# A change to a kernel

A Trainium2 kernel in raw Bass. Each change is traced through the code before it is run; then its result is given, and at the end why.

## The inputs

From the reference program:

~~~python
D_MODEL = 1024
BATCH = 1
SEQ = 256
DEPTH = 1
CHUNK = 64
MIX_WIDTH = D_MODEL
CONV_WIDTH = MIX_WIDTH // 2
CONV_KSIZE = 31
RW_WIDTH = MIX_WIDTH - CONV_WIDTH
RW_HEAD_DIM = 64
RW_HEADS = RW_WIDTH // RW_HEAD_DIM
LORA_W = 64
LORA_A = 64
LORA_G = 128
RW_PROJ = 3 * RW_WIDTH + LORA_W + LORA_A + LORA_G
IN_PROJ = 2 * CONV_WIDTH + RW_PROJ
PEER_HEADS = 8
PEER_NKEYS = 128
PEER_TOPK = 16
PEER_QDIM = 256
PEER_N_EXPERTS = PEER_NKEYS * PEER_NKEYS
PEER_TOKEN_BLOCK = 128
ALPHA = (2.0 * DEPTH) ** 0.25
BETA = (8.0 * DEPTH) ** -0.25
LN_EPS = 1e-5
GN_EPS = 64e-5
MEM_LEN = 256
HEAD_DIM = 64
EPS = 1e-6
CONV_CH = D_MODEL // 4
MOBA_WIDTH = D_MODEL // 2
N_MOBA_HEADS = MOBA_WIDTH // HEAD_DIM
GLA_WIDTH = D_MODEL // 4
N_GLA_HEADS = 4
GLA_DV = GLA_WIDTH // N_GLA_HEADS
GLA_DK = GLA_DV // 2
GLA_KEY_WIDTH = N_GLA_HEADS * GLA_DK
GLA_GATE_RANK = 16
GLA_GATE_NORMALIZER = 16.0
GLA_CHUNK = 64
MOBA_BLOCK = 256
MOBA_TOPK = 3
MOBA_QCHUNK = 32
CONV_K = 3
N_XATTN_HEADS = 4
def setup_inputs(seed=0):
    out = dict(first_inputs(seed))
    for name, value in second_inputs(seed + 1).items():
        if name != "x":
            out[name + "_2"] = value
    return out
def setup_inputs(seed=0):
    import zlib
    import numpy as np
    out = dict(_drawn_inputs(seed))
    spreads = {}
    factors = {'cond_b': 3.762,
     'conv_b': 6.8,
     'conv_ln_g': 8.0,
     'conv_ln_b': 8.0,
     'rw_w2': 8.0,
     'rw_a0': 8.0,
     'rw_kk': 8.0,
     'rw_ka': 7.241,
     'rw_rk': 3.635,
     'rw_lnx_g': 8.0,
     'rw_lnx_b': 8.0,
     'sc_conv_b_2': 6.086,
     'gla_b_gate_2': 8.0,
     'gla_norm_g_2': 3.992,
     'norm_xattn_g_2': 8.0,
     'norm_mem_g_2': 7.272,
     'ffn_conv_b_2': 23.459,
     'norm_ffn_g_2': 8.0}
    for name, (base, spread) in spreads.items():
        noise = np.random.default_rng([zlib.crc32(name.encode()), seed]).standard_normal(out[name].shape)
        drawn = base * np.exp(spread * noise) if base else spread * noise
        out[name] = __import__('jax').numpy.asarray(drawn.astype(out[name].dtype))
    for name, factor in factors.items():
        out[name] = (out[name] * factor).astype(out[name].dtype)
    return out
~~~

## The kernel

This version passes the check below. Parts that the changes do not touch are left out, as marked.

~~~python
from contextlib import ExitStack
import math
import concourse.bass as bass
from concourse import mybir
F32 = mybir.dt.float32
U32 = mybir.dt.uint32
F32R = mybir.dt.float32r
ALU = mybir.AluOpType
ACT = mybir.ActivationFunctionType
AX = mybir.AxisListType.X
P = 128
SEQ = 256
D = 1024
# ... lines 14 to 24 left out
PEER_H = 8
TOPK = 16
# ... lines 27 to 38 left out
LAST = SEQ // P * PEER_H - 1
# ... lines 40 to 115 left out
HELD_FROM = {("query", 1, 0): ("h2_P", 0), ("y2", 0, 0): ("h2_P", 1)}
HELD_UNTIL = {("mem_T", 0, 0): ("h2_P", 0), ("mix_T", 0, 0): ("h2_P", 1)}
def assign_banks():
    bank_of, before = {}, {}
    job_in, kept, turn = [None] * BANKS, set(), 0
    for job, _ in JOBS:
# ... lines 122 to 124 left out
        if job in HELD_FROM:
            rows = HELD_FROM[job]
# ... lines 127 to 129 left out
            bank_of[rows], before[rows] = b, (job_in[b], job_in[b + 1])
            job_in[b] = job_in[b + 1] = rows
# ... lines 132 to 158 left out
for _tile in RAW_TILES:
    RAW_AT.append((COLS, sum(n for _, n in _tile)))
# ... lines 161 to 163 left out
def weight_blocks():
    blocks = [(("cond", 2), 0, ("mod", 2)), (("cond", 0), 1, ("mod", 0)), (("cond", 3), 2, ("mod", 3)),
# ... lines 166 to 168 left out
              (("cond", 5), 2, ("mod", 5)), (("held", "rows"), 0, ("mix_T", 1, 1)), (("cond", 6), 1, ("mod", 6)),
# ... lines 170 to 184 left out
def block_kernel(nc, A, out):
    ctx = ExitStack()
    with ctx:
        sems, counts = {}, {}
        def sem(name):
            if name not in sems:
                sems[name] = ctx.enter_context(nc.semaphore(name))
            return sems[name]
# ... lines 193 to 196 left out
        emptied = {"act": sem("emptied_by_act"), "dve": sem("emptied_by_dve"), "dots": sem("u_free")}
# ... lines 198 to 202 left out
        for t in range(NT):
            turn["h2_P", t] = ("dots", (t + 1) * PEER_H * TOPK)
# ... lines 205 to 229 left out
        iota = sb("iota", [P, TOPK])
# ... lines 231 to 233 left out
        keep_mu = sb("keep_mu", [P, 14])
        keep_ka = sb("keep_ka", [P, 4])
        eps = sb("eps", [P, 4])
        st = sb("st", [P, 64])
        mem_kv = sb("mem_kv", [P, 4 * SEQ])
        m_k, m_v = (mem_kv[:, 2 * SEQ * i:2 * SEQ * (i + 1)].rearrange("p (a b) -> p a b", a=2) for i in range(2))
        silu_c = mem_kv[:, :].rearrange("p (k t) -> p k t", t=P)
        ARENA = 28160
        arena = sb("arena", [P, ARENA])
        arena_at = nc.sbuf_base - 4 * ARENA
        def at(off, *shape):
            v = arena[:, off:off + math.prod(shape)]
            if len(shape) == 2:
                v = v.rearrange("p (a b) -> p a b", b=shape[1])
            elif len(shape) == 3:
                v = v.rearrange("p (a b c) -> p a b c", b=shape[1], c=shape[2])
            elif len(shape) == 4:
                v = v.rearrange("p (a b c d) -> p a b c d", b=shape[1], c=shape[2], d=shape[3])
            return v
        sig_w, cum, rate_a, kk = (at(1024 * i, NPAIR, SEQ) for i in range(4))
        pairs = at(0, NHEAD, 4, P)
        rw = at(4096, 14, SEQ)
        r_, k_, v_ = rw[:, 0:4, :], rw[:, 4:8, :], rw[:, 8:12, :]
        inv, invT = at(4096, NHEAD, P), at(6144, NHEAD, P)
        gate_g = at(7680, NPAIR, SEQ)
        kr = at(8704, NPAIR, NT, 2, P)
        bd, kd = at(10752, NPAIR, SEQ), at(11776, NPAIR, SEQ)
        v_t = at(12800, NT, RW_W)
        km = at(13824, NT, NHEAD, 2, HD)
        bend_t, kend_t = at(15872, NT, RW_W), at(16896, NT, RW_W)
        T0 = 17920
        off_t = at(T0, 2, NHEAD, P)
        inv_w = at(T0 + 2048, NHEAD, P)
        wu = at(T0 + 3072, NT, 2, NHEAD, HD)
        rdw = at(T0 + 5120, NT, NPAIR, P)
        phi = at(T0 + 6144, 2, NPAIR, P)
        psi = at(T0 + 7168, 3, NPAIR, P)
        y_rw = at(26624, NPAIR, SEQ)
        state = at(T0, 2, NPAIR, P)
        u_pad = at(T0, 4, CONV_K - 1 + SEQ)
        conv = at(T0 + 1144, 4, SEQ)
        conv_t = at(T0 + 2168, 4, SEQ)
        conv_r = at(T0 + 3192, SEQ)
        taps = at(15872, 2, 2, SEQ)
        tmp = at(T0 + 3448, NPAIR, SEQ)
        grow = at(T0 + 4472, NPAIR, SEQ)
        kend, bend = at(T0 + 5496, NPAIR, SEQ), at(T0 + 6520, NPAIR, SEQ)
        raw, raw_c = at(T0 + 3448, 5, P), at(T0 + 4088, P)
        cond_b = at(27648, 512)[0:12, :]
        xn = at(12800, NT, D)
        chunk_decay = st[:, 32:48].rearrange("p (a b) -> p a b", b=NCH)
        hi_h1, lo_h1 = (parts(f"{n}_h1", arena_at + 4 * off, KD, SEQ) for n, off in (("hi", 25464), ("lo", 10752)))
        hi_in = [parts(f"hi_in_{i}", arena_at + 4 * off, KD, 2 * P) for i, off in enumerate((0, 2048, 8704))]
        ln1_g, ln1_b = at(18688, D), at(19712, D)
        h2 = at(24832, NT, D)
        y_sq, y_rs = at(8704, NPAIR, SEQ), at(9728, NPAIR, SEQ)
        gate1, shift2, scale2, gate2 = (ring[:, 0, i * D:(i + 1) * D] for i in range(4))
        keysT = ring[:, 2, 0:2 * PEER_H * P].rearrange("p (a b) -> p a b", b=P)
        q_of = ring[:, 2, 2 * PEER_H * P:2 * PEER_H * P + 4 * SEQ].rearrange("p (a b c) -> p a b c", a=2, b=2)
        memx = ring[:, 2, 0:NT * D].rearrange("p (a b) -> p a b", b=D)
        memT = ring[:, 2, NT * D:].rearrange("p (a b) -> p a b", b=SEQ)
        s12 = at(0, NT * PEER_H + 1, 2 * NKEYS)
        u_rows, v_rows = at(4352, 8, D), at(12544, 8, D)
        diag = at(20736, 2, 8, P)
        xn1, y_dve = at(0, NT, D), at(2048, D)
        ln2_g, ln2_b = (hT[:, 4 * i:4 * i + 4, :].rearrange("p a b -> p (a b)") for i in range(2))
        TK = 23808
        tk = at(TK, 2, NKEYS)
        cand = at(TK + 256, TOPK, TOPK)
        hit = at(TK + 512, 2, TOPK, TOPK)
        SM = 22784
        best = at(SM, 2, TOPK)
        best_i = at(SM + 32, 2 * TOPK).bitcast(U32).rearrange("p (a b) -> p a b", b=TOPK)
        best_f = at(SM + 64, 2, TOPK)
        sc = at(SM + 96, TOPK)
        sc_i = at(SM + 112, TOPK).bitcast(U32)
        half_i = at(SM + 128, 2 * TOPK).bitcast(U32).rearrange("p (a b) -> p a b", b=TOPK)
        half_f = at(SM + 160, 2, TOPK)
        picked = at(SM + 192, 2, TOPK)
        gate_e = at(SM + 224, TOPK)
# ... lines 314 to 320 stand in the diff
        cpad = at(1024, 2, 2 + SEQ)
        q2, k2 = at(1544, 4, SEQ), at(2568, 4, SEQ)
        v2 = at(3592, NT, 512)
        gqk, gq, gk, gv = at(4616, 2, SEQ), at(4616, SEQ), at(4872, SEQ), at(5128, NT, SEQ)
        go, glr = at(5640, 2, SEQ), at(6152, SEQ)
        sc2, pT2 = at(6408, NHEAD, 3 * P), at(9480, NHEAD, 3 * P)
        y2T = at(12552, KD, SEQ)
        lo_y2, hi_y2 = (parts(f"{n}_y2", arena_at + 4 * off, KD, SEQ) for n, off in (("lo", 12552), ("hi", 1544)))
        hi_out = [parts(f"hi_out_{i}", arena_at + 4 * off, KD, 512) for i, off in enumerate((19808, 23904))]
        G0 = 14600
        g_b, g_e, g_i, g_l = (at(G0 + 256 * i, SEQ) for i in range(4))
        qd, kdd, kend2 = (at(G0 + 1024 + 256 * i, SEQ) for i in range(3))
        kend2_t = at(G0 + 1792, NT, P)
        g_at = at(G0 + 2048, 4, NT, P)
        g_s = at(G0 + 3072, 3, SEQ)
        g_u = at(G0 + 3840, SEQ)
        g_o, g_q = at(G0 + 4096, 2, SEQ), at(G0 + 4608, 2, SEQ)
        hi_proj = parts("hi_proj", arena_at + 4 * 19808, 3, KD, 2 * P)
        hi_lr = parts("hi_lr", arena_at + 4 * 28000, KD, 16)
        xn2 = at(20480, NT, D)
        xq = at(0, 2, SEQ)
        xs, xsT = at(512, 4, 2, SEQ), at(2560, 4, 2, SEQ)
        xoT = at(4608, 2, SEQ)
        ffT = at(0, FF_PAIRS, SEQ)
        ff_u = at(5632, 4, 2, SEQ)
        hi_w = parts("hi_w", arena_at + 4 * 7680, 4, 2 * KD, P)
        hi_down = parts("hi_down", arena_at + 4 * 7680, 8, D)
        hi_ff, lo_ff = (parts(f"{n}_ff", arena_at + 4 * off, FF_PAIRS, SEQ) for n, off in (("hi", 15872), ("lo", 0)))
        hi_h = parts("hi_h", arena_at + 4 * 25952, KD, SEQ)
        top, total = at(28128, NHEAD, NT), at(28144, NHEAD, NT)
        fin_g = at(22528, D)
        fin = at(23552, NT, D)
        def down_part(kt):
            return (2 * (FF_PAIRS - 4) + kt) % 8
        def source(kind, *i):
            def cols(w, a, b):
                return w.rearrange("(k p) n -> p k n", p=P)[:, :, a:b]
            def slot_cols(s, n):
                return ring[:, s, 0:KD * n].rearrange("p (k n) -> p k n", n=n)
            if kind == "cond":
                return lambda s: [(slot_cols(s, 512), cols(A["cond_w"], 512 * i[0], 512 * i[0] + 512))]
            if kind in ("w_in", "w_in_2"):
                w = A[kind] if kind == "w_in" else A[kind][0]
                a, b = 512 * i[0], min(512 * i[0] + 512, 2816 if kind == "w_in" else 3072)
                return lambda s: [(slot_cols(s, b - a), cols(w, a, b))]
            if kind == "w_lr":
                return lambda s: [(slot_cols(s, 16), cols(A["w_in_2"][0], 3072, 3088)),
                                  (ring[0:16, s, 128:256], A["gla_w_gate_2"][0])]
            if kind == "lora":
                return lambda s: [(ring[0:64, s, 0:512], A["rw_w2"]), (ring[64:128, s, 0:512], A["rw_a2"]),
                                  (ring[:, s, 512:1024], A["rw_g2"])]
            if kind == "w_out":
                return lambda s: [(ring[:, s, :].rearrange("p (k n) -> p k n", n=D),
                                   A["w_out"].rearrange("(k p) n -> p k n", p=P)[:, 4 * i[0]:4 * i[0] + 4, :])]
            if kind == "w_out_2":
                return lambda s: [(slot_cols(s, 512), cols(A["w_out_2"][0], 512 * i[0], 512 * i[0] + 512))]
            if kind == "wq":
                return lambda s: [(slot_cols(s, 512), cols(A["peer_wq"], 512 * i[0], 512 * i[0] + 512))]
            if kind == "held":
                return lambda s: []
            if kind == "mem":
                return lambda s: [(memx, A["mem_2"][0].rearrange("(t p) d -> p t d", p=P))]
            if kind == "keys":
                return lambda s: [(ring[:, s, 1024 * e:1024 * e + 1024].rearrange("p (h d) -> p h d", d=P),
                                   A[n].rearrange("h n d -> n h d")) for e, n in enumerate(("peer_k1", "peer_k2"))]
            if kind == "wkv":
                return lambda s: [(slot_cols(s, 512), cols(A["xattn_wkv_2"][0], 0, 512))]
            if kind == "wq_2":
                return lambda s: [(slot_cols(s, 256), cols(A["xattn_wq_2"][0], 0, 256))]
            if kind == "wo_2":
                return lambda s: [(ring[:, s, 0:2 * D].rearrange("p (k n) -> p k n", n=D),
                                   A["xattn_wo_2"][0].rearrange("(k p) n -> p k n", p=P))]
            if kind == "up":
                a, b = 256 * i[0], min(256 * i[0] + 256, FF)
                return lambda s: [(ring[:, s, :].rearrange("p (k g n) -> p k g n", g=2, n=256)[:, :, g, 0:b - a],
                                   cols(A["ffn_w_up_2"][0], g * FF + a, g * FF + b)) for g in range(2)]
            if kind == "down":
                w, a, b = A["ffn_w_down_2"][0], 512 * i[0], min(512 * i[0] + 512, FF)
                n = (b - a) // P
                got = [(lambda s: (ring[:, s, 0:n * D].rearrange("p (k n) -> p k n", n=D),
# ... lines 401 to 407 left out
        for name, s, _ in BLOCKS:
# ... lines 409 to 423 left out
        def loaded(eng, *name):
            s, n, _ = place[name]
# ... lines 426 to 440 left out
        def _(sp):
            for t in range(NT):
                sp.dma_start(x[:, t, :], A["x"][0, t * P:(t + 1) * P, :]).then_inc(sem(f"x_in_{t}"), 16)
# ... lines 444 to 448 left out
                    if last_job is not None:
                        computed(sp, *last_job)
                    else:
                        sp.wait_ge(down_used, 4 * (last[1] + 1))
                before[s] = (name, free_after)
                if name == ("w_lr",):
                    sp.wait_ge(sem("v_in_7"), 2 * NT * PEER_H * 16)
                for dst, src in loads:
                    sp.dma_start(dst, src).then_inc(slot_in[s], 16)
            for t in range(NT):
                sp.wait_ge(sem("out_ready"), t + 1)
                sp.dma_start(out[0, t * P:(t + 1) * P, :], fin[:, t, :]).then_inc(sem("out_done"), 16)
            sp.wait_ge(sem("out_done"), 16 * NT)
        @block.gpsimd
        def _(pool):
            take_step, signal, settled = own_steps(pool, sem("pool_steps"))
            g = nc.gpsimd
            def step(ins):
                take_step(ins)
                settled()
            signal(g.memset(ones[:, :], 1.0), sem("ones_ready"))
            settled()
            step(g.memset(ident[:, :], 0.0))
            signal(g.affine_select(out=ident[:, :], in_=ident[:, :], pattern=[[-1, P]], compare_op=ALU.not_equal, fill=1.0,
                                   base=0, channel_multiplier=1), sem("ident_ready"))
            settled()
            for i, value in enumerate((LN_EPS, GN_EPS, RMS_EPS, 1.0)):
                last = g.memset(eps[:, i:i + 1], value)
                step(last) if i < 3 else signal(last, sem("eps_ready"))
            settled()
            for e in (3, 4):
                signal(g.memset(raw[:, e, :], 0.0), sem("raw_zero"))
                settled()
            step(g.memset(u_pad[:, :, 0:CONV_K - 1], 0.0))
            step(g.memset(zeros[:, :], 0.0))
            step(g.memset(mean_all[:, :], 1.0 / CONV_W))
            step(g.memset(same_head[:, :], 0.0))
            step(g.memset(mean_head[:, :], 0.0))
            for e in range(2):
                h = slice(HD * e, HD * e + HD)
                step(g.memset(same_head[h, h], 1.0))
                step(g.memset(mean_head[h, h], 1.0 / HD))
            step(g.memset(restart[:, :], 1.0))
            step(g.memset(restart[:, 0:SEQ:CHUNK], 0.0))
            for i in range(2):
                step(g.affine_select(out=earlier[:, i, :], in_=same_head[:, :], pattern=[[1, P]], compare_op=ALU.is_ge,
                                     fill=0.0, base=i - 1, channel_multiplier=-1))
            step(g.memset(level[:, :, :], 0.0))
            for i in range(6):
                b = 2 ** i
                v = level[:, i, :].rearrange("p (n e j) -> p n e j", e=2, j=b)[:, :, 1, :]
                step(g.memset(v, 1.0))
                step(g.affine_select(out=v, in_=v, pattern=[[-2 * b, P // (2 * b)], [0, b]], compare_op=ALU.is_ge, fill=0.0,
                                     base=0, channel_multiplier=1))
                step(g.affine_select(out=v, in_=v, pattern=[[2 * b, P // (2 * b)], [0, b]], compare_op=ALU.is_ge, fill=0.0,
                                     base=b - 1, channel_multiplier=-1))
            for i, back in enumerate((0, -P, 0)):
                v = alibi[:, i * P:(i + 1) * P]
                step(g.iota(v, pattern=[[1, P]], base=back, channel_multiplier=-1, allow_small_or_imprecise_dtypes=True))
                if back == 0:
                    step(g.affine_select(out=v, in_=v, pattern=[[-1, P]], compare_op=ALU.is_ge, fill=-1e30, base=0,
                                         channel_multiplier=1))
            step(g.iota(iota[:, :], pattern=[[1, TOPK]], base=0, channel_multiplier=0, allow_small_or_imprecise_dtypes=True))
            step(g.memset(gla_same[:, :], 0.0))
            for h in range(4):
                last = g.memset(gla_same[32 * h:32 * h + 32, HD * h:HD * h + HD], 1.0)
                step(last) if h < 3 else signal(last, consts_ready)
            pool.wait_ge(sem("first_tap"), 1)
            for k in range(1, CONV_K):
                pool.wait_ge(sem("tap_ready"), k)
                signal(g.tensor_tensor(conv[:, 2:4, :], conv[:, 2:4, :], taps[:, k % 2, :, :], ALU.add), sem("taps_added"))
                settled()
            pool.wait_ge(sem("y_conv_ready"), 4)
            for t in range(NT):
                pool.wait_ge(sem("pairs_ready"), t + 1)
                for i, b in enumerate((2, 4, 8, 16, 32)):
                    if i >= 2:
                        computed(pool, "inv_w", t, b // 4, 1)
                    elif t:
                        computed(pool, "inv_w", t - 1, 16 * 2 ** i, 1)
# ... lines 529 to 558 stand in the diff
        @block.tensor
        def _(pe):
            state_of = {"n": 0}
            def early(*name):
                was_emptied(pe, *JOB_BEFORE[name])
                return bank(*name)
            def begin(*name):
                n = number[name]
                assert n == state_of["n"], (name, JOBS[state_of["n"]])
                state_of["n"] += 1
                if JOB_BEFORE[name]:
                    was_emptied(pe, *JOB_BEFORE[name])
                return bank(*name)
            def done(ins):
                ins.then_inc(mm_done, 1)
            mm = nc.tensor.matmul
            def weights(n, *name):
                return slot(*name)[:, 0:KD * n].rearrange("p (k n) -> p k n", n=n)
            def project_T(b, w, tiles, src, width=P):
                for i, f in enumerate(tiles):
                    for k in range(KD):
                        last = mm(b[0:width, i * SEQ:(i + 1) * SEQ], w[:, k, f * P:f * P + width], src[:, k, :],
                                  start=(k == 0), stop=(k == KD - 1))
                return last
            def project(b, w, src, t, n0, n1, at_col=0):
                for k in range(w.shape[1]):
                    last = mm(b[:, at_col:at_col + n1 - n0], src[:, k, t * P:(t + 1) * P], w[:, k, n0:n1],
                              start=(k == 0), stop=(k == w.shape[1] - 1))
                return last
            def transposes(b, tiles):
                for i, v in enumerate(tiles):
                    last = nc.tensor.transpose(b[0:v.shape[1], i * P:i * P + v.shape[0]], v, ident[0:v.shape[0], 0:v.shape[0]])
                return last
            pe.wait_ge(sem("ident_ready"), 1)
            pe.wait_ge(sem("c_in"), 16)
            done(nc.tensor.transpose(begin("c_T")[:, 0:KD], raw_c[0:KD, :], ident[0:KD, 0:KD]))
            def modulation(i):
                b = begin("mod", i)
                w = weights(512, "cond", i)
                mm(b, ident[0:12, i:i + 1].to_broadcast([12, P]), cond_b, start=True, stop=False)
                n = WEIGHED.get(i, 0)
                if n < KD:
                    loaded(pe, "cond", i)
                for k in range(n, KD):
                    last = mm(b, silu_c[:, k, :], w[:, k, :], start=False, stop=(n == 0 and k == KD - 1))
                if n:
                    pe.wait_ge(sem("mod_weighed"), list(WEIGHED).index(i) + 1)
                    last = mm(b, ones[:, :], w[:, 0, :], start=False, stop=True)
                done(last)
            def input_T(i):
                was_emptied(pe, "mod", i)
                pe.wait_ge(sem("h_ready"), i + 1)
                for t in range(NT):
                    b = begin("x_T", t, i)
                    done(transposes(b, [xn[:, t, (4 * i + q) * P:(4 * i + q + 1) * P] for q in range(4)]))
            was_emptied(pe, "c_T")
            pe.wait_ge(sem("cond_b_in"), 16)
            pe.wait_ge(sem("ones_ready"), 1)
            for i in (2, 0, 3):
                modulation(i)
            input_T(0)
            modulation(1)
            input_T(1)
            was_emptied(pe, "x_T", 1, 1)
            def products(out_, stationary, moving, first, last):
                (sh, sl), (mh, ml) = stationary, moving
                mm(out_, sh, mh, start=first, stop=False)
                mm(out_, sh, ml, start=False, stop=False)
                return mm(out_, sl, mh, start=False, stop=last)
            def split_in(kind, i):
                b = begin(kind, i)
                p = SPLIT_IN.index((kind, i))
                pe.wait_ge(sem("in_split"), p + 1)
                hi, lo = hi_in[p % 3], in_columns(low, kind, i)[0]
                for e in range(2):
                    f = slice(e * P, (e + 1) * P)
                    for k in range(KD):
                        last = products(b[:, e * SEQ:(e + 1) * SEQ], (hi[:, k, f], lo[:, k, f]), (hi_h1[:, k, :], lo_h1[:, k, :]),
                                        k == 0, k == KD - 1)
                done(last)
# ... lines 639 to 878 left out
            for t in range(NT):
# ... lines 880 to 884 left out
                for what, h in FIRST_SCORES:
                    if (what, h, t) == ("query", 1, 0):
                        place_h2(0)
                    query(h, t) if what == "query" else scores(h, t)
            fill = level[:, 0:4, :].rearrange("p a b -> p (a b)")
            def sum_v(n, acc, between=None):
                for r in range(2):
                    first = V_ON_DVE if isinstance(n, int) and (n, r) == (LAST, 1) else 0
                    for j in range(first, 8):
                        pe.wait_ge(sem(f"v_in_{j}"), n * 32 + 16 * (r + 1))
                        if j % 4 == 0 or j == first:
                            pe.wait_ge(sem("diag_ready"), n * 4 + (2 * r + j // 4 + 1))
                        for i in range(2):
                            last = mm(acc[i], diag[:, r, j, :], v_rows[:, j, i * 512:(i + 1) * 512], start=False, stop=False)
                        last.then_inc(sem("v_free"), 1)
# ... lines 900 to 930 left out
            for t in range(NT):
# ... lines 932 to 940 left out
                with pe.Fori(2 if t == 0 else t * PEER_H + 1, PEER_H if t == 0 else LAST) as n:
                    sum_v(n, acc)
                if t:
                    sum_v(LAST, acc)
# ... lines 945 to 1115 left out
        def _(act):
# ... lines 1117 to 1135 left out
            act.dma_start(raw_c[0:KD, :], A["c"].rearrange("a (k p) -> (a k) p", p=P)).then_inc(sem("c_in"), 16)
            act.dma_start(cond_b, A["cond_b"].rearrange("(a b) -> a b", b=512)).then_inc(sem("cond_b_in"), 16)
            loads = {}
            for e, tile in enumerate(RAW_TILES):
                at_ = 0
                for name, n in tile:
                    if name == "gla_norm_g_2":
                        for q in range(2):
                            loads.setdefault(e, []).append((raw[at_:at_ + 1, e, HD * q:HD * q + HD], A[name]))
                    elif name in ("ffn_a", "ffn_g"):
                        f0, full = (0 if name == "ffn_a" else FF), FF // P
                        for q in range(4):
                            src = A["ffn_conv_b_2"][0] if q == 0 else A["ffn_conv_w_2"][0, q - 1]
# ... lines 1149 to 1152 left out
                    else:
                        flat = A[name]
# ... lines 1155 to 1295 left out
            for dst, name in ((ln1_g, "ln1_g"), (ln1_b, "ln1_b")):
                act.dma_start(dst, A[name].partition_broadcast(P)).then_inc(sem("rows_in"), 16)
# ... lines 1298 to 1327 left out
            def activate(n, between=None):
                for r in range(2):
                    act.wait_ge(sem("u_free"), n * 16 + 8 * (r + 1))
# ... lines 1331 to 1333 left out
                    if not isinstance(n, int) or n * 2 + r > 1:
                        act.wait_ge(sem("v_free"), n * 16 + 8 * (r - 1))
# ... lines 1336 to 1338 left out
                    if r == 0 and not (isinstance(n, int) and n == LAST):
# ... lines 1340 to 1355 left out
            for what, h in FIRST_SCORES:
                query(h, 0) if what == "query" else scores(h, 0)
                if (what, h) == ("query", 1):
                    soft(1)
                elif (what, h) == ("scores", 1):
                    std(1, 0)
            input_T(1)
            for what, h in FIRST_SCORES:
                query(h, 1) if what == "query" else scores(h, 1)
# ... lines 1365 to 1367 left out
            for dst, name in ((ln2_g, "ln2_g"), (ln2_b, "ln2_b")):
                act.dma_start(dst, A[name].partition_broadcast(P)).then_inc(sem("rows2_in"), 16)
# ... lines 1370 to 1384 left out
            for t in range(NT):
# ... lines 1386 to 1389 left out
                with act.Fori(2 if t == 0 else t * PEER_H + 1, PEER_H if t == 0 else LAST) as n:
                    activate(n)
            activate(LAST)
# ... lines 1393 to 1513 left out
            act.dma_start(fin_g, A["final_norm_g_2"].partition_broadcast(P)).then_inc(sem("fin_g_in"), 16)
# ... lines 1515 to 1548 left out
        def _(dve):
# ... lines 1550 to 1620 left out
            def in_low(p):
                (w, _), (dst, _) = in_columns(slot, *SPLIT_IN[p]), in_columns(low, *SPLIT_IN[p])
# ... lines 1623 to 1824 left out
            def pick(m, done_before):
# ... lines 1826 to 1832 left out
                s(v.tensor_copy(tk.rearrange("p a b -> p (a b)"), s12[:, bass.ds(m, 1), :].rearrange("p a b -> p (a b)")))
# ... lines 1834 to 1847 left out
                s(v.tensor_tensor(cand, best[:, 0, :].unsqueeze(2).to_broadcast([P, TOPK, TOPK]),
                                  best[:, 1, :].unsqueeze(1).to_broadcast([P, TOPK, TOPK]), ALU.add))
# ... lines 1850 to 1864 left out
                s(v.tensor_scalar(half_i[:, 1, :], sc_i, TOPK - 1, None, ALU.bitwise_and))
# ... lines 1866 to 1868 left out
                s(v.tensor_tensor(hit, half_f.unsqueeze(3).to_broadcast([P, 2, TOPK, TOPK]),
                                  iota[:, :].unsqueeze(1).unsqueeze(1).to_broadcast([P, 2, TOPK, TOPK]), ALU.is_equal))
                w()
                s(v.tensor_tensor(hit, hit, best_f.unsqueeze(2).to_broadcast([P, 2, TOPK, TOPK]), ALU.mult))
# ... lines 1873 to 1875 left out
                v.scalar_tensor_tensor(out=experts[:, bass.ds(m * TOPK, TOPK)], in0=picked[:, 0, :], scalar=float(NKEYS),
                                       in1=picked[:, 1, :], op0=ALU.mult, op1=ALU.add).then_inc(sem("experts_ready"), 1)
# ... lines 1878 to 1880 left out
                s(v.tensor_scalar(gates[:, bass.ds(m * TOPK, TOPK)], gate_e, st[:, 51:52], None, ALU.mult))
                w()
                assert n[0] == HEAD_STEPS, n[0]
            def dots(n, t, between=None, after=None):
                if isinstance(n, int) and n % PEER_H == 0:
                    dve.wait_ge(sem("h2_placed"), t + 1)
                for r in range(2):
                    for j in range(8):
                        dve.wait_ge(sem(f"u_in_{j}"), n * 32 + 16 * (r + 1))
                        ins = v.scalar_tensor_tensor(out=u_rows[:, j, :], in0=u_rows[:, j, :], scalar=1.0, in1=h2_banks[t],
                                                     op0=ALU.mult, op1=ALU.mult, accum_out=z[:, r, j:j + 1])
                        ins.then_inc(sem("u_free"), 1)
                    dve.wait_ge(sem("gelu_ready"), n * 2 + (r + 1))
                    v.tensor_tensor(aw[:, r, :], gz[:, r, :], gates[:, bass.ds(n * TOPK + 8 * r, 8)], ALU.mult
                                    ).then_inc(sem("weights_ready"), 1)
                    if r == 0 and not (isinstance(n, int) and n == LAST):
# ... lines 1897 to 1921 left out
            with dve.Fori(PEER_H + 1, LAST) as n:
                dots(n, 1)
            dots(LAST, 1)
# ... lines 1925 to 1929 left out
            dve.wait_ge(sem("weights_ready"), 2 * LAST + 2)
            for j in range(V_ON_DVE):
                dve.wait_ge(sem(f"v_in_{j}"), LAST * 32 + 32)
                if j == 0:
                    step(v.tensor_scalar(y_dve, v_rows[:, j, :], aw[:, 1, j:j + 1], None, ALU.mult))
                else:
                    step(v.scalar_tensor_tensor(out=y_dve, in0=v_rows[:, j, :], scalar=aw[:, 1, j:j + 1], in1=y_dve, op0=ALU.mult,
# ... lines 1937 to 1959 left out
            def residual(name, *tiles):
                for job, _ in JOBS:
# ... lines 1962 to 1973 left out
            def proj_low(p):
                (w, _), (dst, _) = proj_columns(slot, PROJ[p]), proj_columns(low, PROJ[p])
# ... lines 1976 to 2143 left out
_INS = ["x", "c", "cond_w", "cond_b", "w_in", "mu_shift", "conv_w", "conv_b", "conv_ln_g", "conv_ln_b", "rw_w0", "rw_w2",
        "rw_a0", "rw_a2", "rw_g2", "rw_kk", "rw_ka", "rw_rk", "rw_lnx_g", "rw_lnx_b", "w_out", "ln1_g", "ln1_b", "peer_wq",
        "peer_k1", "peer_k2", "peer_u", "peer_v", "ln2_g", "ln2_b", "mem_2", "norm_mix_g_2", "w_in_2", "sc_conv_w_2",
# ... lines 2147 to 2163 left out
~~~

## The check

Each version is built for the chip and then run in the instruction-level simulator with its race detector on. The run must end, and the outputs must be finite and agree with the reference within bounds. A version can fail by a data race, a semaphore race, a deadlock, NaN or inf, wrong values, a read of memory that it has not written, or a refusal by the build. The simulator fills memory that was never written with NaN and refuses most reads of bytes that still belong to an earlier tile.

## Change 1, to the kernel above

~~~diff
--- before.py
+++ after.py
@@ -314,7 +314,7 @@
         z = at(SM + 240, 2, 8)
         gz = at(SM + 256, 2, 8)
         aw = at(SM + 272, 2, 8)
-        stage = at(SM + 864, 2 * TOPK).bitcast(U32).rearrange("p (a b) -> p a b", b=TOPK)
+        stage = at(SM + 864, 2 * TOPK).bitcast(U32)
         experts = at(SM + 304, (NT * PEER_H + 1) * TOPK).bitcast(U32)
         gates = at(SM + 592, (NT * PEER_H + 1) * TOPK)
         cb, ch2 = at(0, 2, SEQ), at(512, 2, SEQ)
@@ -529,30 +529,28 @@
                     signal(g.tensor_tensor(off_t[:, i % 2, :, :], pairs[:, :, 0, :],
                                            level[:, i + 1, :].unsqueeze(1).to_broadcast([P, NHEAD, P]), ALU.mult),
                            sem("off_ready"))
-            def copy_rows(n):
-                pool.wait_ge(sem("experts_ready"), n + 1)
-                g.tensor_copy(stage[:, n % 2, :], experts[:, n * TOPK:(n + 1) * TOPK]).then_inc(sem("staged"), 1)
-            def gather(n):
-                pool.wait_ge(sem("staged"), n + 1)
-                for r in range(2):
-                    left = (2 * n + r - 1) * 8
-                    for j in range(8):
-                        if left >= 0:
-                            pool.wait_ge(sem("u_free"), left + j + 1)
-                        row = stage[:, n % 2, 8 * r + j:8 * r + j + 1]
-                        g.indirect_dma_start(u_rows[:, j, :], None, A["peer_u"], bass.IndirectOffsetOnAxis(ap=row, axis=0)
-                                             ).then_inc(sem(f"u_in_{j}"), 16)
-                    for j in range(8):
-                        if left >= 0:
-                            pool.wait_ge(sem("v_free"), left + j + 1)
-                        row = stage[:, n % 2, 8 * r + j:8 * r + j + 1]
-                        g.indirect_dma_start(v_rows[:, j, :], None, A["peer_v"], bass.IndirectOffsetOnAxis(ap=row, axis=0)
-                                             ).then_inc(sem(f"v_in_{j}"), 16)
-                        if (r, j) == (1, 3) and n < LAST:
-                            copy_rows(n + 1)
-            copy_rows(0)
-            for n in range(LAST + 1):
-                gather(n)
+            def row_of(i):
+                n, q = divmod(i, 4 * 8)
+                return n, q // 16, q // 8 % 2, q % 8
+            def copy_row(i):
+                n, r, _, j = row_of(i)
+                if i % (4 * 8) == 0:
+                    pool.wait_ge(sem("experts_ready"), n + 1)
+                g.tensor_copy(stage[:, i % 32:i % 32 + 1], experts[:, n * TOPK + 8 * r + j:n * TOPK + 8 * r + j + 1]
+                              ).then_inc(sem("staged"), 1)
+            for i in range(8):
+                copy_row(i)
+            for i in range(4 * 8 * (LAST + 1)):
+                n, r, of_v, j = row_of(i)
+                left = (2 * n + r - 1) * 8
+                rows, table, what = (v_rows, "peer_v", "v") if of_v else (u_rows, "peer_u", "u")
+                if left >= 0:
+                    pool.wait_ge(sem(f"{what}_free"), left + j + 1)
+                pool.wait_ge(sem("staged"), i + 1)
+                g.indirect_dma_start(rows[:, j, :], None, A[table], bass.IndirectOffsetOnAxis(ap=stage[:, i % 32:i % 32 + 1], axis=0)
+                                     ).then_inc(sem(f"{what}_in_{j}"), 16)
+                if i + 8 < 4 * 8 * (LAST + 1):
+                    copy_row(i + 8)
             pool.wait_ge(sem("out2_high"), 1)
             w, dst = (m("w_out_2", 0).rearrange("p (k n) -> p k n", n=512) for m in (slot, low))
             signal(g.tensor_tensor(dst, w, hi_out[0][:, :, :], ALU.subtract), sem("out2_split_0"))
~~~

### Trace

1. The diff, hunk by hunk.
   - `stage` stays at SM+864 with 32 words, as U32, but becomes flat `[P, 32]` instead of `[P, 2, 16]`.
   - `copy_rows` and `gather` are replaced by `row_of`, `copy_row` and one loop of 4*8*16 = 512 gathers.
   - Each gather has its own one-column copy into slot `i % 32`, made 8 gathers ahead.
   - `staged` now counts 512 copies instead of 16. The waits on `experts_ready`, `u_free` and `v_free`, and the increments of `u_in_j` and `v_in_j`, move into the new loop.

2. Space and shape. SM = 22784, so `stage` covers 23648 to 23680. `gates` covers SM+592 for 17*16 = 272 words, ending at 23648. `tk` starts at 23808. The range is unchanged and touches neither neighbour. Both `stage[:, i % 32:i % 32 + 1]` and the `experts` slice are `[P, 1]`, U32 and in SBUF, so the GpSimd copy is legal. The offset operand was `[P, 1]` before and remains so. Expert numbers are below 128*128 = 16384, exact even through an fp32 datapath.

3. Does `row_of` keep the gather order and semaphore counts?
   - i=0 gives (0,0,0,0), the first u row. i=8 gives (0,0,1,0), v round 0. i=16 gives (0,1,0,0), u round 1. i=31 gives (0,1,1,7).
   - i=260 gives n=8, q=4: r=0, u, j=4. i=511 gives n=15, r=1, v, j=7.
   - This is the old order: u 0..7, then v 0..7, for each round. `u_in_j` and `v_in_j` each gain 16 per round and finish at 512. The SP wait `2 * NT * PEER_H * 16` is also 512, so it closes.

4. Does each gather use the right expert? `copy_row` reads column `n * TOPK + 8 * r + j` and ignores `of_v`, so copies 0 and 8 both read column 0. Copies 16 and 24 both read column 8, and copy 260 reads 128+4 = 132. These are the columns the old block copy put at `8 * r + j`. The u and v gathers of one expert therefore agree.

5. Is each slot written before its gather reads it? Copies 0..7 precede the loop. At trip i the copies issued are 0..i+7, and the wait is `staged >= i + 1`. At i=0 it needs 1 of 8. At i=504 all 512 have been issued and it needs 505. At i=511 it needs 512. The guard `i + 8 < 512` stops copying after i=503, so no wait asks for more than is issued.

6. Can a later copy satisfy that wait in place of copy i? Up to 8 copies may be outstanding, where previously the wait asked for every copy issued. The Trainium skill, on the GPSIMD engine, says an instruction completes when all eight cores are done, with writes landed, and that each Q7 is strict FIFO. Every core must finish copy i before working on copy i+1, so the (i+1)-th increment implies copy i has landed. All printed increments come from this one engine. The out-of-order danger described for DMA semaphores does not apply to these copies.

7. Is a slot overwritten while an earlier gather still reads its offset? Copy i+8 reuses the slot of gather i-24. The first reuse is i=24: copy 32 into slot 0, formerly gather 0, u round 0 j=0. Gather 16 (u round 1, j=0) had `left` = 0 and waited for `u_free >= 1`. DVE increments `u_free` after waiting for `u_in_0 >= 16` and consuming the row. Per the DMA page, the full 16 means the data has landed, so gather 0 is finished.

8. The same for the other parity. At i=32 (n=1, r=0, u, j=0), copy 40 takes slot 8 from gather 8, v round 0 j=0. Gather 24 (v round 1, j=0) waited for `v_free >= 1`, which PE increments after `v_in_0 >= 16` and the matmuls using that row. In general, for a u trip of round R, old gather i-24 is v round R-2, and trip i-8 waited for `v_free >= (R-2)*8+j+1`. For a v trip of round R, the old gather is u round R-1, and trip i-8 waited for `u_free >= (R-1)*8+j+1`. Both waits precede the copy on the Pool queue.

9. The last reuse. i=503 is n=15, r=0, q=23 by divmod (503 = 15*32+23), so a correction is needed: q=23 gives r=1, u, j=7. Copy 511 takes slot 31 from gather 479, which is n=14, q=31: v round 29, j=7. Trip 495 is n=15, q=15: v round 30, j=7, with wait 29*8+8 = 240. That covers round 29. `V_ON_DVE` removes `v_free` increments only in round 31, which no Pool wait requires: the largest v wait is 248, for round 30.

10. Are experts ready when copied? Copy 32n waits for `experts_ready >= n + 1`, and the next 31 copies follow on the same queue. DVE increments it when the head's `experts` write completes. Initially copy 0 waits for 1 and copies 1..7 belong to head 0. The last wait is at copy 480, for 16. Later heads are written to other columns, so those writes do not meet these reads.

11. Can the moved wait close a cycle? Formerly head n+1 was awaited after v gather (r=1, j=3). Now copy 32(n+1) follows trip 32n+24, which is (r=1, v, j=0), so v rows 1..7 of that round are held until `experts_ready >= n + 2`.
   - DVE's `dots(n)` needs u rows through round 2n+1, all already issued.
   - ACT's wait is `n * 16 + 8 * (r - 1)`. At r=1 this is 16n, v rounds 0..2n-1, all issued earlier. For r=0 it is 16n-8, covered too.
   - ACT's printed `v_free` wait takes whole-round values, so rows 1..3 of the current round cannot satisfy one that row 0 leaves unsatisfied.
   - The printed PE loop needs v row j before row j+1. Were a query or scores job inside round r=1 between rows 1 and 3, and the next pick dependent on it, a cycle would follow. Those PE `between` lines are left out. The printed DVE and ACT branches following each half are guarded by `if r == 0`, which points to work placed after the first half. No printed line closes a cycle.

12. Does moving u gathers change their waits? Trip 16 waits `u_free >= 1` while u round 0 is already gathered. Copy 24, issued after trip 16, does not wait for experts. Only multiples of 32 do, so no other wait for experts is added.

13. Do neighbouring bytes conflict? At trip 24, copy 32 writes slot 0 while gathers 16..24 may still be reading slots 16..24. The slots are distinct words. A Pool copy running beside a DVE operation with two SBUF inputs only contends for the shared port, which delays whichever issues second. Pool-to-SWDGE visibility is covered by the `staged` wait before every gather.

14. Weighing. Data order, slot reuse, index values and counts all close in the printed code. The riskiest new access is copy i+8 over the offset of gather i-24. It is closed by `pool.wait_ge(sem(f"{what}_free"), left + j + 1)` at trip i-8. The remaining uncertainty is the earlier `experts_ready` wait against unseen PE interleaving, with a deadlock as the possible result. The printed dependencies favour a pass.

Verdict before the run: it passes the check (chance of passing: 86 in 100).

### Result

The version passed the check. It also gave the right result on a Trainium2 chip.

## Why change 1 passed

A near version failed with a data race:

~~~text
RaceCondition: Single-core race (core 0)
WRITE(arena) without proper synchronization with prior op READ(arena) that updates u_in_0 to 16, but this WRITE only waited on u_in_0 >= 0.
Prior Instruction I-440 :  PL DMACopy out=[dt.float32@arena_set+4352:[[28160, 128], [1, 1024]]] in=[dt.float32@in_peer_u_set:[[1024, 16384], [1, 1024]], dt.uint32@arena_set+23648:[[28160, 128], [1, 1]], R[Pool_last_index_438]] queue=qPoolDynamic mode=Copy oob_is_err=True cce_op=AluOpType.bypass single_packet=False ant_dge_precooked=False  update:S[u_in_0]+=16
[cut]
~~~

From that version to this one:

~~~diff
--- before.py
+++ after.py
@@ -315,5 +315,5 @@
         gz = at(SM + 256, 2, 8)
         aw = at(SM + 272, 2, 8)
-        stage = at(SM + 864, TOPK).bitcast(U32)
+        stage = at(SM + 864, 2 * TOPK).bitcast(U32)
         experts = at(SM + 304, (NT * PEER_H + 1) * TOPK).bitcast(U32)
         gates = at(SM + 592, (NT * PEER_H + 1) * TOPK)
@@ -537,5 +537,5 @@
                 if i % (4 * 8) == 0:
                     pool.wait_ge(sem("experts_ready"), n + 1)
-                g.tensor_copy(stage[:, i % 16:i % 16 + 1], experts[:, n * TOPK + 8 * r + j:n * TOPK + 8 * r + j + 1]
+                g.tensor_copy(stage[:, i % 32:i % 32 + 1], experts[:, n * TOPK + 8 * r + j:n * TOPK + 8 * r + j + 1]
                               ).then_inc(sem("staged"), 1)
             for i in range(8):
@@ -548,5 +548,5 @@
                     pool.wait_ge(sem(f"{what}_free"), left + j + 1)
                 pool.wait_ge(sem("staged"), i + 1)
-                g.indirect_dma_start(rows[:, j, :], None, A[table], bass.IndirectOffsetOnAxis(ap=stage[:, i % 16:i % 16 + 1], axis=0)
+                g.indirect_dma_start(rows[:, j, :], None, A[table], bass.IndirectOffsetOnAxis(ap=stage[:, i % 32:i % 32 + 1], axis=0)
                                      ).then_inc(sem(f"{what}_in_{j}"), 16)
                 if i + 8 < 4 * 8 * (LAST + 1):
~~~

The place most easily broken is the reuse of an offset word while an earlier gather may still read it. At trip i, `copy_row(i + 8)` writes slot `(i + 8) % 32`, last used by gather i-24. The first case is trip 24, where copy 32 writes slot 0 of gather 0. Trip 16 had already passed `pool.wait_ge(sem(f"{what}_free"), left + j + 1)` with `u_free >= 1`. DVE gives that increment only after `u_in_0 >= 16`, so gather 0 had finished. For later trips, the same line at trip i-8 protects gather i-24.

In the near version `stage` had 16 words, indexed `i % 16`. Copy i+8 then reused the slot of gather i-8. At trip 8, copy 16 wrote slot 0 with `left` = -8, so no free wait had run. The message fits this: the prior read I-440 takes its offset at arena+23648, which is SM + 864 or slot 0, updates `u_in_0` to 16, and the write "only waited on u_in_0 >= 0". The part of the message shown prints no instruction for the write; copy 16 is likely.

The rule comes from the message and the skill's DMA page: only the full 16 proves that a DMA is done, so issue order on Pool does not release its offset word. The race was reported by the simulator; the near version on a chip is not run.

The trace in hindsight. The forecast was right. Step 7 decided it, with step 8 carrying it to both row kinds: copy 32 takes the slot of gather 0, and trip 16 waited for `u_free >= 1`. Step 9 recounts correctly at the end: copy 511 replaces gather 479, and trip 495 waits for `v_free >= 240`.

Step 9 first takes r=0 for trip 503 and corrects it to r=1 itself.

Step 11 rested on left-out PE lines. The result settles its doubt about an `experts_ready` cycle: the simulator run and the chip run both ended. Step 6 used the per-core FIFO order for several outstanding copies; the detector accepted that order and the chip gave right values.

To carry over. When a look-ahead copy refills a ring of DMA offset words, subtract the ring size from the copy's index to find the gather it overwrites, and check that a wait already passed on the issuing queue implies that gather's full completion count, starting with the first trips where waits are skipped.
